# A change to a kernel

A Trainium2 kernel in raw Bass. Each change is traced through the code before it is run; then its result is given, and at the end why.

## The inputs

From the reference program:

~~~python
D_MODEL = 1024
BATCH = 1
SEQ = 512
DEPTH = 1
CTX_LEN = 256
GRID_W = 64
NORM_EPS = 1e-6
RW_HEAD = 64
RW_HEADS = D_MODEL // RW_HEAD
RW_DIM = RW_HEADS * RW_HEAD
RW_DECAY_LORA = 64
RW_AAA_LORA = 64
RW_GATE_LORA = 128
RW_GN_EPS = 64e-5
RW_COLS = 3 * RW_DIM + 2 * RW_DECAY_LORA + 2 * RW_AAA_LORA + RW_GATE_LORA
RW_SPLITS = (RW_DIM, 2 * RW_DIM, 3 * RW_DIM, 3 * RW_DIM + 2 * RW_DECAY_LORA, 3 * RW_DIM + 2 * RW_DECAY_LORA + 2 * RW_AAA_LORA)
SSM_DIM = 2 * D_MODEL
SSM_HEAD = 64
SSM_HEADS = SSM_DIM // SSM_HEAD
SSM_GROUPS = 4
SSM_HPG = SSM_HEADS // SSM_GROUPS
SSM_STATE = 128
SSM_CONV = 5
SSM_CHUNK = 128
SSM_BC = SSM_GROUPS * SSM_STATE
SSM_CONV_DIM = SSM_DIM + 2 * SSM_BC
SSM_COLS = SSM_DIM + SSM_CONV_DIM + 2 * SSM_HEADS
GATE_COLS = 2 * D_MODEL
N_IN = RW_COLS + SSM_COLS + GATE_COLS
IN_SPLITS = (RW_COLS, RW_COLS + SSM_COLS)
N_EXPERTS = 16
EXPERT_FF = 1024
EC_CAPACITY = 2
F32 = jnp.float32
DEPTH_2 = 2
N_MIXERS = 2
N_HGRN_LAYERS = DEPTH_2 // 2
def setup_inputs(seed=0):
    out = dict(first_inputs(seed))
    for name, value in second_inputs(seed + 1).items():
        if name != "x":
            out[name + "_2"] = value
    return out
def setup_inputs(seed=0):
    import zlib
    import numpy as np
    out = dict(_drawn_inputs(seed))
    spreads = {}
    factors = {'norm2_post': 8.0,
     'rw_w2': 3.039,
     'rw_a0': 3.124,
     'rw_ln_w': 6.165,
     'rw_ln_b': 5.531,
     'ssm_conv_b': 2.825,
     'ssm_d': 4.442,
     'ssm_norm': 4.393,
     'ctx_2': 3.279,
     'norm1_g_2': 4.995,
     'norm2_g_2': 2.816,
     'attn_q_gain_2': 8.0,
     'attn_k_gain_2': 8.0,
     'attn_sink_2': 8.0,
     'hgrn_o_gain_2': 8.0,
     'hgrn_lb_logits_2': 6.599,
     'ffn_conv_b_2': 8.0}
    for name, (base, spread) in spreads.items():
        noise = np.random.default_rng([zlib.crc32(name.encode()), seed]).standard_normal(out[name].shape)
        drawn = base * np.exp(spread * noise) if base else spread * noise
        out[name] = jnp.asarray(drawn.astype(out[name].dtype))
    for name, factor in factors.items():
        out[name] = (out[name] * factor).astype(out[name].dtype)
    return out
~~~

## The kernel

This version passes the check below. Parts that the changes do not touch are left out, as marked.

~~~python
from contextlib import ExitStack
import numpy as np
import concourse.bass as bass
from concourse import mybir
F32 = mybir.dt.float32
ALU = mybir.AluOpType
ACT = mybir.ActivationFunctionType
AX = mybir.AxisListType.X
P = 128
BANK = 512
class Stage(ExitStack):
    def __init__(self, nc):
        super().__init__()
        self.nc, self.sems = nc, []
    def sem(self, name):
        self.sems.append(self.nc.alloc_semaphore(name))
        return self.sems[-1]
# ... lines 18 to 25 left out
def dense(nc, name, w, x_v, out_v, k_tiles, tokens, groups, width):
# ... lines 27 to 29 left out
    half = cols // 2
    with Stage(nc) as ctx:
        sb = lambda n, shape: ctx.enter_context(nc.sbuf_tensor(f"{name}_{n}", shape, F32))
        sem = lambda n: ctx.sem(f"{name}_{n}")
# ... lines 34 to 38 left out
        w_loaded = [sem(f"w_loaded{s}") for s in range(2)]
# ... lines 40 to 45 stand in the diff
                with eng.Fori(first, pairs) as i:
                    step(i * 2, 0, i)
                    step(i * 2 + 1, 1, i)
            if odd:
                step(groups - 1, 0, pairs)
        with nc.Block() as block:
            @block.sync
            def _(sp):
                def load(g, s):
                    sp.dma_start(w_slot[s][:], w[bass.ds(g, 1)].rearrange("a p k n -> (a p) k n")).then_inc(w_loaded[s], 16)
# ... lines 56 to 63 left out
            def _(pe):
# ... lines 65 to 74 left out
                        last.then_inc(acc_ready, 1)
# ... lines 76 to 82 stand in the diff
                eng.sem_inc(evacuated[b], 1)
                each(eng, copy_out)
# ... lines 85 to 91 left out
            def _(pool):
                def store(g, s, i):
# ... lines 94 to 102 stand in the diff
CH = 128
# ... lines 104 to 107 left out
def rwkv(nc, pt, loras, params, edges, consts, ya):
    w2, a2, g2 = loras
    with Stage(nc) as ctx:
        def sb(n, shape):
            return ctx.enter_context(nc.sbuf_tensor(f"rw_{n}", shape, F32))
        def sem(n):
            return ctx.sem(f"rw_{n}")
# ... lines 115 to 117 left out
        par = sb("par", [P, 16])
# ... lines 119 to 156 left out
        outp = keff[:, 1, 0:LAT]
# ... lines 158 to 162 left out
        raw_used, cols_ready, sq_ready = sem("raw_used"), sem("cols_ready"), sem("sq_ready")
# ... lines 164 to 166 left out
        tr_ready, tr_copied = sem("tr_ready"), sem("tr_copied")
# ... lines 168 to 174 stand in the diff
        def con(ap):
# ... lines 176 to 179 left out
        with nc.Block() as block:
            @block.sync
            def _(sp):
                for dst, src in ((ident, "ident"), (mask_g, "mask_g"), (mask_l, "mask_l"), (level_t, "level_t"),
                                 (blockones, "blockones"), (keep, "keep"), (edge, None)):
                    sp.dma_start(dst[:], consts[src] if src else edges).then_inc(const_in, 16)
# ... lines 186 to 191 stand in the diff
                        sp.dma_start(dst, src).then_inc(edge_in, 16)
                with sp.Fori(0, 8) as i:
                    sp.wait_ge(raw_used, i + 1)
# ... lines 195 to 207 stand in the diff
                    dve.tensor_scalar(out, u[:, 1:PADDED - 1], c, None, ALU.mult)
                    dve.drain()
                    dve.scalar_tensor_tensor(out, u[:, 0:PADDED - 2], m0, out, ALU.mult, ALU.add)
# ... lines 211 to 216 stand in the diff
                dve.memset(tiny[:, 0:1], -1e-12)
# ... lines 218 to 232 left out
                dve.drain().then_inc(raw_used, 1)
                with dve.Fori(0, 8) as i:
# ... lines 235 to 241 left out
                    for n in range(3):
                        shift(rkv[:, n, :], raw[:, n, :], col[:, n:n + 1], par[:, 2 * n:2 * n + 1], par[:, 2 * n + 1:2 * n + 2])
                    dve.drain().then_inc(raw_used, 1)
                    dve.tensor_scalar(kk[:], rkv[:, 1, :], par[:, 10:11], None, ALU.mult)
                    dve.drain()
# ... lines 247 to 253 stand in the diff
                        dve.tensor_scalar(keff[:, d, :], aa[:, d, :], par[:, 11:12], col[:, 7:8], ALU.mult, ALU.add)
# ... lines 255 to 351 left out
            def _(act):
# ... lines 353 to 356 left out
                with act.Fori(0, 8) as i:
# ... lines 358 to 396 left out
                    act.wait_ge(red_ready, i * 3 + 3)
# ... lines 398 to 400 left out
                    act.drain().then_inc(red_done, 1)
# ... lines 402 to 406 left out
            def _(pool):
                with pool.Fori(0, 8) as i:
# ... lines 409 to 419 left out
                    for pair in range(3):
                        for lv in range(1, LEVELS + 1):
                            for q in range(2):
                                n = (pair * LEVELS + lv - 1) * 2 + q
# ... lines 424 to 436 stand in the diff
# ... lines 437 to 535 left out
                    pe.matmul(big[:, 2, :], blockones[:], ys[:, 1, :], start=True, stop=True).then_inc(red_ready, 1)
# ... lines 537 to 541 left out
def ssm(nc, pt, dt_bias, a_log, d_skip, params, consts, u_out):
    with Stage(nc) as ctx:
        def sb(n, shape):
            return ctx.enter_context(nc.sbuf_tensor(f"ss_{n}", shape, F32))
        def sem(n):
            return ctx.sem(f"ss_{n}")
# ... lines 548 to 559 left out
        par = sb("par", [P, 6, 8])
# ... lines 561 to 563 left out
        ez = sb("ez", [P, 4, LAT])
# ... lines 565 to 580 left out
# ... lines 581 to 587 stand in the diff
# ... lines 588 to 590 left out
        with nc.Block() as block:
            @block.sync
            def _(sp):
                for dst, src in ((ident[:], consts["ident"]), (tri[:], consts["tri"]), (ones[:], consts["ones"]), (bias[:], dt_bias),
# ... lines 595 to 616 stand in the diff
# ... lines 617 to 637 left out
                for c in range(6):
                    fl = lambda k: kinds[:, k, c].rearrange("p d h -> p (d h)")
# ... lines 640 to 646 stand in the diff
                    for t in range(6):
                        dve.tensor_scalar(xbc[:, t, :], raw[:, t, 0:CV_OUT], par[:, t, 0:1], None, ALU.mult)
                    for k in range(1, CONV):
                        dve.drain()
                        for t in range(6):
                            dve.scalar_tensor_tensor(xbc[:, t, :], raw[:, t, k:k + CV_OUT], par[:, t, k:k + 1], xbc[:, t, :], ALU.mult, ALU.add)
                    dve.drain().then_inc(S["raw_used"], 1)
                    dve.tensor_tensor(xbc[:], xbc[:], par[:, :, 5:6].to_broadcast([P, 6, CV_OUT]), ALU.add)
                    dve.drain().then_inc(S["conv_done"], 1)
# ... lines 656 to 671 left out
                    ns = 0
                    for d, n in steps:
                        c = ORDER[d][n]
                        if n < 5:
                            dve.tensor_tensor(heads(hf[:]), heads(h[:, n % 2]), mine[:, ETOT, c, d].unsqueeze(2).to_broadcast([P, GH, 64]), ALU.mult)
                            dve.drain()
                            dve.wait_ge(S["state_ready"], g * 10 + (ns + 1))
                            dve.tensor_tensor(h[:, (n + 1) % 2], hf[:], big[:, state_bank, :], ALU.add)
                            ns += 1
                            dve.drain().then_inc(S["h_done"], 1)
# ... lines 682 to 700 left out
                        if d == 0 and n == 5:
                            dve.memset(h[:, 0, :], 0.0)
                            dve.drain().then_inc(S["h_done"], 1)
                    dve.wait_ge(S["z_exp"], g + 1)
                    dve.tensor_tensor(z[:], z[:], ez[:], ALU.mult)
                    dve.drain()
                    dve.wait_ge(S["ty_copied"], g * 4 + 4)
                    for t in range(4):
                        dve.tensor_tensor(ez[:, t].rearrange("p (r c) -> p r c", c=GRID), yf[:, t].rearrange("p (c r) -> p r c", r=ROWS),
                                          z[:, t].rearrange("p (r c) -> p r c", c=GRID), ALU.mult)
# ... lines 711 to 716 stand in the diff
# ... lines 717 to 729 left out
# ... lines 730 to 743 stand in the diff
# ... lines 744 to 754 left out
                    for t in range(4):
                        act.wait_ge(S["ty_ready"], g * 4 + (t + 1))
                        act.copy(yf[:, t], big[:, tr_bank[t % 2], :]).then_inc(S["ty_copied"], 1)
            @block.gpsimd
            def _(pool):
                heads = lambda ap: ap.rearrange("p (h n) -> p h n", n=64)
                with pool.Fori(0, 4) as g:
# ... lines 762 to 765 left out
                    for d, n in steps:
                        c = ORDER[d][n]
                        if n < 5:
                            if ns >= 2:
                                pool.wait_ge(S["state_ready"], g * 10 + (ns - 1))
                            pool.tensor_tensor(heads(xw[:, ns % 2]), heads(xtok[:, c]), mine[:, WJ, c, d].unsqueeze(2).to_broadcast([P, GH, 64]), ALU.mult).then_inc(S["xw_done"], 1)
                            ns += 1
                        if n >= 2:
# ... lines 774 to 776 left out
                            for half in range(2):
                                b = 2 * m + half
# ... lines 779 to 784 stand in the diff
# ... lines 785 to 796 left out
                with pe.Fori(0, 4) as g:
# ... lines 798 to 821 left out
                    m = ns = 0
                    for d, n in steps:
# ... lines 824 to 836 stand in the diff
# ... lines 837 to 846 left out
                    for t in range(4):
                        if t >= 2:
                            pe.wait_ge(S["ty_copied"], g * 4 + (t - 1))
                        for c in range(4):
                            last = pe.transpose(big[:, tr_bank[t % 2], c * CH:(c + 1) * CH], ys[:, c, t * CH:(t + 1) * CH], ident[:])
                        last.then_inc(S["ty_ready"], 1)
                    pe.wait_ge(S["ty_copied"], g * 4 + 4)
# ... lines 854 to 862 left out
        def sem(n):
            return ctx.sem(f"{name}_{n}")
# ... lines 865 to 877 left out
        x_ready, scaled, h_ready, stored = sem("x_ready"), sem("scaled"), sem("h_ready"), sem("stored")
# ... lines 879 to 999 left out
        loaded, squares, square_used, rstd_done, eps_set, done, stored = (ctx.sem(f"bn_{n}") for n in (
            "loaded", "squares", "square_used", "rstd_done", "eps_set", "done", "stored"))
# ... lines 1002 to 1042 left out
        stored = [ctx.sem(f"gs_stored{s}") for s in range(2)]
# ... lines 1044 to 1075 left out
N_EXP, CAP = 16, 64
# ... lines 1077 to 1091 left out
        S = {n: ctx.sem(f"ro_{n}") for n in (
            "loaded logits maxed exped aff_done rows_ready slots_done cols_ready hot_done weighted_done ht_ready ht_copied xe_ready xe_copied sel_ready sel_copied stored").split()}
# ... lines 1094 to 1197 left out
def experts(nc, xe_in, sel_in, w1, w3, w2, out):
    with Stage(nc) as ctx:
        def sb(n, shape):
            return ctx.enter_context(nc.sbuf_tensor(f"ex_{n}", shape, F32))
        def sem(n):
            return ctx.sem(f"ex_{n}")
# ... lines 1204 to 1216 left out
        up_ready, act_done, hid_done, down_ready, ye_done = sem("up_ready"), sem("act_done"), sem("hid_done"), sem("down_ready"), sem("ye_done")
        out_ready, out_done, stored = sem("out_ready"), sem("out_done"), [sem("stored0"), sem("stored1")]
        with nc.Block() as block:
            @block.sync
            def _(sp):
                def load13(e, half):
                    for m, w in enumerate((w1, w3)):
                        sp.dma_start(w13[half][:, m], w[bass.ds(e, 1), half].rearrange("a p k n -> (a p) k n")).then_inc(w13_in[half], 16)
                def load2(e, half):
                    sp.dma_start(w2s[half][:], w2[bass.ds(e, 1), half].rearrange("a p k n -> (a p) k n")).then_inc(w2_in[half], 16)
# ... lines 1227 to 1232 left out
                with sp.Fori(1, N_EXP) as e:
                    for half in range(2):
# ... lines 1235 to 1250 stand in the diff
                                    last = pe.matmul(big[:, 2 * half + m, f * CAP:(f + 1) * CAP], w13[half][:, m, k, f * P:(f + 1) * P],
                                                     xe[:, k, bass.ds(e * CAP, CAP)], start=(k == 0), stop=(k == KD - 1))
# ... lines 1253 to 1267 stand in the diff
                    for k in range(KD):
# ... lines 1269 to 1271 left out
            def _(act):
                with act.Fori(0, N_EXP // 2) as e2:
# ... lines 1274 to 1294 stand in the diff
                        dve.drain().then_inc(hid_done, 1)
# ... lines 1296 to 1309 left out
def attention(nc, qkv, sinks, gains, consts, o_out):
    with Stage(nc) as ctx:
# ... lines 1312 to 1325 left out
        big = ctx.enter_context(nc.psum_tensor("at_big", [P, 8, 512], F32))
# ... lines 1327 to 1333 stand in the diff
            lo, hi = max(0, b - 1), min(3, b + 1)
# ... lines 1335 to 1338 left out
        with nc.Block() as block:
            @block.sync
            def _(sp):
                for dst, src in ((ident, "ident"), (blockones, "blockones"), (turn, "turn"), (cos, "cos"), (sin, "sin"), (mask, "window")):
# ... lines 1343 to 1357 stand in the diff
                dve.wait_ge(S["const_in"], 128)
                with dve.Fori(0, 4) as g:
                    dve.wait_ge(S["head_in"], g * 64 + 64)
                    dve.tensor_copy(sink4[:], sink[:, bass.ds(g * 4, 4)])
# ... lines 1362 to 1375 left out
                    def maxima(u):
# ... lines 1377 to 1379 left out
                        dve.wait_ge(S["scores"], g * NU + (u + 1))
                        if u >= 2:
                            dve.wait_ge(S["den_done"], g * NU + (u - 1))
# ... lines 1383 to 1397 left out
                    def denominators(u):
                        st_u = st[:, u % 2]
                        dve.wait_ge(S["exped"], g * NU + (u + 1))
# ... lines 1401 to 1405 left out
                    def transposed(u):
                        w = width(units[u][1]) + 256
                        dve.wait_ge(S["pt_ready"], g * NU + (u + 1))
                        dve.tensor_copy(pt_s[:, u % 2, 0:w], flat[:, 2048:2048 + w]).then_inc(S["pt_copied"], 1)
                    maxima(0)
                    for u in range(NU):
                        if u + 1 < NU:
# ... lines 1413 to 1415 left out
                            transposed(u - 1)
# ... lines 1417 to 1422 stand in the diff
                    act.activation(rstd[:], flat[:, 0:3072].rearrange("p (k n) -> p k n", k=3)[:, :, 0:TOK], ACT.Ln, scale=1.0 / HD, bias=eps[:])
# ... lines 1424 to 1427 left out
                    act.copy(vt[:].rearrange("p c n -> p (c n)"), big[:, 6, 0:384]).then_inc(S["vt_copied"], 1)
# ... lines 1429 to 1437 stand in the diff
                        w = width(b)
                        st_u, bank = st[:, u % 2], 2 * (u % 2)
                        act.wait_ge(S["maxed"], g * NU + (u + 1))
                        if u >= 2:
                            act.wait_ge(S["pt_ready"], g * NU + (u - 1))
# ... lines 1443 to 1450 left out
                    outputs(NU - 1)
            @block.gpsimd
            def _(pool):
                with pool.Fori(0, 4) as g:
                    for u in range(NU):
# ... lines 1456 to 1467 stand in the diff
# ... lines 1468 to 1477 left out
                    def scores(u):
# ... lines 1479 to 1481 left out
                        if u >= 2:
                            pe.wait_ge(S["exped"], g * NU + (u - 1))
# ... lines 1484 to 1488 left out
                    def transposes(u):
                        pe.wait_ge(S["scaled"], g * NU + (u + 1))
                        if u:
                            pe.wait_ge(S["pt_copied"], g * NU + u)
                        for k in range(width(units[u][1]) // CH + 2):
                            last = pe.transpose(flat[:, 2048 + k * CH:2048 + (k + 1) * CH], p[:, u % 2, k * CH:(k + 1) * CH], ident[:])
                        last.then_inc(S["pt_ready"], 1)
                    def values(u):
                        h, b = units[u]
                        lo, hi = window(b)
# ... lines 1499 to 1505 stand in the diff
                        last.then_inc(S["pv_ready"], 1)
                    scores(0)
                    for u in range(NU):
                        if u + 1 < NU:
# ... lines 1510 to 1514 left out
def dense_glu(nc, name, w, conv, x_t, out_t, tokens, groups):
# ... lines 1516 to 1520 left out
    with Stage(nc) as ctx:
        def sb(n, shape):
            return ctx.enter_context(nc.sbuf_tensor(f"{name}_{n}", shape, F32))
        def sem(n):
            return ctx.sem(f"{name}_{n}")
# ... lines 1526 to 1534 left out
# ... lines 1535 to 1540 stand in the diff
        def each(eng, step, first=0):
            with eng.Fori(first, pairs) as i:
# ... lines 1543 to 1546 left out
        with nc.Block() as block:
            @block.sync
            def _(sp):
                def load(g, s):
                    sp.dma_start(w_slot[s][:], w[bass.ds(g, 1)].rearrange("a p k n -> (a p) k n")).then_inc(w_loaded[s], 16)
# ... lines 1552 to 1560 left out
            def _(pe):
                pe.wait_ge(x_loaded, 32)
                def products(g, s, i):
# ... lines 1564 to 1570 stand in the diff
# ... lines 1571 to 1579 left out
# ... lines 1580 to 1607 stand in the diff
                        dve.drain()
                        dve.scalar_tensor_tensor(conved[:, c], gate[:, c, 2:2 + out_w], cp[:, c, 2:3], conved[:, c], ALU.mult, ALU.add)
                        dve.drain().then_inc(conv_done, 1)
                        dve.wait_ge(sig_done, g * 2 + (c + 1))
                        dve.tensor_tensor(conved[:, c], conved[:, c], sg[:, c], ALU.mult)
# ... lines 1613 to 1619 stand in the diff
                                if lo < hi:
                                    dve.tensor_tensor(stage[s][:, c, lo:hi], conved[:, c, lo + o:hi + o], acc_v[c][:, h, lo - h * span:hi - h * span], ALU.mult)
                        dve.drain().then_inc(value_done, 1)
                each(dve, values)
# ... lines 1624 to 1634 stand in the diff
def hgrn(nc, hp, lb_logits, gain, consts, out):
    with Stage(nc) as ctx:
# ... lines 1637 to 1656 left out
        S = {n: ctx.sem(f"hg_{n}") for n in (
            "const_in pads lb_done head_in sig_done f_done logs_done run_ready decays_done lev_right lev_left lev_exp lev_q lev_k kd_done "
            "tr_ready tr_copied pair_ready pair_done a_done st_ready st_done o_ready o_copied sum_ready rstd_done head_done stored").split()}
# ... lines 1660 to 1662 left out
        with nc.Block() as block:
            @block.sync
            def _(sp):
                for dst, src in ((ident, consts["ident"]), (ones, consts["ones"]), (keep, consts["keep"]), (masks, consts["pairs"]), (logits, lb_logits), (gains, gain)):
# ... lines 1667 to 1679 stand in the diff
            def _(act):
# ... lines 1681 to 1683 left out
                with act.Fori(0, HG) as i:
# ... lines 1685 to 1715 left out
                    act.drain().then_inc(S["o_copied"], 1)
# ... lines 1717 to 1720 left out
# ... lines 1721 to 1726 stand in the diff
# ... lines 1727 to 1732 left out
                with dve.Fori(0, HG) as i:
# ... lines 1734 to 1787 left out
                    dve.drain().then_inc(S["head_done"], 1)
# ... lines 1789 to 1808 left out
# ... lines 1809 to 1815 stand in the diff
# ... lines 1816 to 1857 left out
                    pe.wait_ge(S["o_copied"], i + 1)
# ... lines 1859 to 1867 left out
        blk,half=2<<k,1<<k
# ... lines 1869 to 1898 left out
def program(nc, a, out):
# ... lines 1900 to 1909 left out
    ya, yb_raw, yb = scratch("ya", [KD, P, LAT]), scratch("yb_raw", [16, P, LAT]), scratch("yb", [16, P, LAT])
# ... lines 1911 to 2029 left out
~~~

## The check

Each version is built for the chip and then run in the instruction-level simulator with its race detector on. The run must end, and the outputs must be finite and agree with the reference within bounds. A version can fail by a data race, a semaphore race, a deadlock, NaN or inf, wrong values, a read of memory that it has not written, or a refusal by the build. The simulator fills memory that was never written with NaN and refuses most reads of bytes that still belong to an earlier tile.

## Change 1, to the kernel above

~~~diff
--- before.py
+++ after.py
@@ -40,6 +40,7 @@
         acc_ready = sem("acc_ready")
         evacuated = [sem(f"evacuated{b}") for b in range(2)]
         stored = [sem(f"stored{s}") for s in range(2)]
+        stage_free = [sem(f"stage_free{s}") for s in range(2)]
         pairs, odd = groups // 2, groups % 2
         def each(eng, step, first=0):
             if pairs > first:
@@ -76,7 +77,7 @@
                 each(pe, products)
             def copies(eng, copy, b):
                 def copy_out(g, s, i):
-                    eng.wait_ge(stored[s], i * 16)
+                    eng.wait_ge(stage_free[s], i + 1)
                     for c in range(b, cols, 2):
                         eng.wait_ge(acc_ready, g * cols + (c + 1))
                         copy(stage[s][:, c, :].rearrange("p (h n) -> p h n", h=spans), acc[b][:, :, 0:span]).then_inc(evacuated[b], 1)
@@ -94,9 +95,11 @@
                     for b in range(2):
                         pool.wait_ge(evacuated[b], g * half + (half + 1))
                     pool.dma_start(out_v[bass.ds(g, 1), :, :, 0:tokens].rearrange("a p c t -> (a p) c t"), stage[s][:]).then_inc(stored[s], 16)
+                    pool.wait_ge(stored[s], i * 16 + 16)
+                    pool.sem_inc(stage_free[s], 1)
+                for s in range(2):
+                    pool.sem_inc(stage_free[s], 1)
                 each(pool, store)
-                for s in range(2):
-                    pool.wait_ge(stored[s], 16 * ((groups + 1 - s) // 2))
 D = 1024
 LAT, CTX = 512, 256
 TOK = LAT + CTX
@@ -168,7 +171,7 @@
         ltm_ready, t1_ready, t1_copied, xx_ready, x_updated = sem("ltm_ready"), sem("t1_ready"), sem("t1_copied"), sem("xx_ready"), sem("x_updated")
         p1_ready, rhs_done, sa_ready, sa_done = sem("p1_ready"), sem("rhs_done"), sem("sa_ready"), sem("sa_done")
         delta_ready, y_ready, state_done, y_copied = sem("delta_ready"), sem("y_ready"), sem("state_done"), sem("y_copied")
-        red_in, red_ready, red_done, tile_done, stored = sem("red_in"), sem("red_ready"), sem("red_done"), sem("tile_done"), sem("stored")
+        red_in, red_ready, red_done, tile_done, stored, out_free = sem("red_in"), sem("red_ready"), sem("red_done"), sem("tile_done"), sem("stored"), sem("out_free")
         edge_sq, edge_exp = sem("edge_sq"), sem("edge_exp")
         def lat(ap):
             return ap[:, 0:LAT].rearrange("p (c n) -> p c n", n=CH)
@@ -186,6 +189,7 @@
                 def streams(dst, row):
                     for a, b, t0 in ((1, LAT + 1, 0), (LAT + 2, PADDED - 1, LAT)):
                         yield dst[:, a:b], pt[row, :, t0:t0 + b - a] if not isinstance(row, bass.DynSlice) else pt[row, :, t0:t0 + b - a].rearrange("a p t -> (a p) t")
+                sp.sem_inc(out_free, 1)
                 sp.wait_ge(cols_ready, 1)
                 for n, row in enumerate((XW_T, XA_T, XG_T)):
                     for dst, src in list(streams(raw[:, n, :], row))[:2 - n // 2]:
@@ -195,13 +199,10 @@
                     for n, row in enumerate((R_T, K_T, V_T)):
                         for dst, src in list(streams(raw[:, n, :], bass.ds(i + row, 1)))[:1 + (n > 0)]:
                             sp.dma_start(dst, src).then_inc(tile_in, 16)
-                    sp.wait_ge(tile_done, i)
+                    sp.wait_ge(tile_done, i + 1)
                     for n, w in enumerate((w2, a2, g2)):
                         sp.dma_start(lora_w[:, n, :], w[:, bass.ds(i * P, P)]).then_inc(tile_in, 16)
                     sp.dma_start(par[:], params[bass.ds(i, 1)].rearrange("a p n -> (a p) n")).then_inc(tile_in, 16)
-                    sp.wait_ge(tile_done, i + 1)
-                    sp.dma_start(ya[bass.ds(i, 1)].rearrange("a p t -> (a p) t"), outp).then_inc(stored, 16)
-                sp.wait_ge(stored, 16 * 8)
             @block.vector
             def _(dve):
                 def shift(out, u, c, m0, m1):
@@ -211,6 +212,7 @@
                     dve.drain()
                     dve.scalar_tensor_tensor(out, u[:, 2:PADDED], m1, out, ALU.mult, ALU.add)
                     dve.drain()
+                dve.sem_inc(tile_done, 1)
                 dve.memset(raw[:], 0.0)
                 dve.memset(sig[:], 0.0)
                 dve.memset(rkv[:], 0.0)
@@ -247,7 +249,7 @@
                     dve.tensor_tensor(sq[:], kk[:], kk[:], ALU.mult)
                     dve.drain().then_inc(sq_ready, 1)
                     dve.wait_ge(exps_done, i + 1)
-                    dve.wait_ge(stored, i * 16)
+                    dve.wait_ge(out_free, i + 1)
                     for d in range(2):
                         dve.tensor_tensor_scan(run[:, d].rearrange("p c n -> p (c n)"), keep[:].rearrange("p c n -> p (c n)"),
                                                sig[:, d].rearrange("p c n -> p (c n)"), 0.0, ALU.mult, ALU.add)
@@ -424,13 +426,17 @@
                                 if n >= 2:
                                     pool.wait_ge(t1_ready, i * 36 + (n - 1))
                                 pool.tensor_tensor(pairs_of(ltm[:, q]), pairs_of(mg[:, 2 * pair + q, :, 0:CH]), level(lv), ALU.mult).then_inc(ltm_ready, 1)
+                    pool.wait_ge(tile_done, i + 2)
+                    pool.dma_start(ya[bass.ds(i, 1)].rearrange("a p t -> (a p) t"), outp).then_inc(stored, 16)
+                    pool.wait_ge(stored, i * 16 + 16)
+                    pool.sem_inc(out_free, 1)
             @block.tensor
             def _(pe):
                 pe.wait_ge(const_in, 16 * 7)
                 with pe.Fori(0, 8) as i:
                     pe.wait_ge(raw_used, i + 1)
                     pe.wait_ge(tile_in, i * 144 + 144)
-                    pe.wait_ge(tile_done, i)
+                    pe.wait_ge(tile_done, i + 1)
                     for d in range(2):
                         for m in range(2):
                             for a, b in shifted_halves:
@@ -581,7 +587,7 @@
         names = ("const_in dt_in dt_ready dtt_ready dtt_copied dta_ready cum_ready cums_done kinds_done group_in raw_used "
                  "permuted conv_done exp_done xbc_done tr_ready tr_copied cb_ready cb_done row_ready seg_done seg_exp g_done "
                  "xw_done xdt_done inter_ready intra_ready y_done state_ready h_done z_exp group_done stored pads mine_done h_zero "
-                 "ty_ready ty_copied").split()
+                 "ty_ready ty_copied out_free").split()
         S = {n: sem(n) for n in names}
         def lat_c(ap):
             return ap[..., 0:LAT].rearrange("p (c n) -> p c n", n=CH)
@@ -595,22 +601,22 @@
                                  (alog[:], a_log), (skip[:], d_skip)):
                     sp.dma_start(dst, src).then_inc(S["const_in"], 16)
                 sp.dma_start(dtf[:, 0, :], pt[DT_T, 0:64, :]).then_inc(S["dt_in"], 16)
+                sp.sem_inc(S["out_free"], 1)
                 sp.wait_ge(S["pads"], 1)
                 with sp.Fori(0, 4) as g:
-                    sp.wait_ge(S["permuted"], g)
-                    sp.wait_ge(S["raw_used"], g)
+                    sp.wait_ge(S["permuted"], g + 1)
+                    sp.wait_ge(S["raw_used"], g + 1)
                     xs_rows = [(0, 4, bass.ds(g * 4 + XBC_T, 4)), (4, 1, bass.ds(g + (XBC_T + 16), 1)), (5, 1, bass.ds(g + (XBC_T + 20), 1))]
                     for a, n, rows in xs_rows:
                         sp.dma_start(nat[:, a:a + n, :], pt[rows, :, 0:LAT].rearrange("a p t -> p a t")).then_inc(S["group_in"], 16)
                         sp.dma_start(raw[:, a:a + n, LAT + 4:LAT + 4 + CTX], pt[rows, :, LAT:TOK].rearrange("a p t -> p a t")).then_inc(S["group_in"], 16)
                     sp.dma_start(par[:], params[bass.ds(g, 1)].rearrange("a p t n -> (a p) t n")).then_inc(S["group_in"], 16)
-                    sp.wait_ge(S["group_done"], g)
+                    sp.wait_ge(S["group_done"], g + 1)
                     sp.dma_start(z[:], pt[bass.ds(g * 4 + Z_T, 4), :, 0:LAT].rearrange("a p t -> p a t")).then_inc(S["group_in"], 16)
-                    sp.wait_ge(S["group_done"], g + 1)
-                    sp.dma_start(u_out[bass.ds(g * 4, 4)].rearrange("a p t -> p a t"), ez[:]).then_inc(S["stored"], 16)
-                sp.wait_ge(S["stored"], 64)
             @block.vector
             def _(dve):
+                for n in ("raw_used", "group_done", "h_done"):
+                    dve.sem_inc(S[n], 1)
                 dve.memset(raw[:], 0.0)
                 dve.memset(one[:], 1.0)
                 dve.drain().then_inc(S["pads"], 1)
@@ -640,7 +646,7 @@
                     dve.tensor_tensor(fl(WJ), fl(WJ), fl(DT), ALU.mult)
                 dve.drain()
                 with dve.Fori(0, 4) as g:
-                    dve.wait_ge(S["permuted"], g + 1)
+                    dve.wait_ge(S["permuted"], g + 2)
                     dve.tensor_copy(mine[:].rearrange("p k c d h -> p (k c d) h"),
                                     kinds[:].rearrange("p k c d h -> p (k c d) h")[:, :, bass.ds(g * GH, GH)])
                     dve.drain().then_inc(S["mine_done"], 1)
@@ -711,6 +717,7 @@
                     dve.drain().then_inc(S["group_done"], 1)
             @block.scalar
             def _(act):
+                act.sem_inc(S["permuted"], 1)
                 act.wait_ge(S["dt_ready"], 1)
                 act.activation(dtf[:, 2, :], dtf[:, 1, :], ACT.Abs)
                 act.drain()
@@ -730,14 +737,14 @@
                 act.drain().then_inc(S["kinds_done"], 1)
                 with act.Fori(0, 4) as g:
                     act.wait_ge(S["group_in"], g * 128 + 128)
-                    act.wait_ge(S["raw_used"], g)
+                    act.wait_ge(S["raw_used"], g + 1)
                     for t in range(6):
                         act.copy(raw[:, t, 2:LAT + 2].rearrange("p (c r) -> p c r", r=ROWS), nat[:, t].rearrange("p (r c) -> p c r", c=GRID))
                     act.drain().then_inc(S["permuted"], 1)
                     act.wait_ge(S["conv_done"], g + 1)
                     act.activation(ex[:], xbc[:], ACT.Sigmoid)
                     act.drain().then_inc(S["exp_done"], 1)
-                    act.wait_ge(S["stored"], g * 16)
+                    act.wait_ge(S["out_free"], g + 1)
                     act.activation(ez[:], z[:], ACT.Sigmoid)
                     act.drain().then_inc(S["z_exp"], 1)
                     for n in range(8):
@@ -779,6 +786,10 @@
                                 pool.wait_ge(S["seg_exp"], g * 16 + (b + 1))
                                 pool.tensor_tensor(seg[:, b % 2], seg[:, b % 2], cbm[:, d, c].unsqueeze(1).to_broadcast([P, 4, CH]), ALU.mult).then_inc(S["g_done"], 1)
                             m += 1
+                    pool.wait_ge(S["group_done"], g + 2)
+                    pool.dma_start(u_out[bass.ds(g * 4, 4)].rearrange("a p t -> p a t"), ez[:]).then_inc(S["stored"], 16)
+                    pool.wait_ge(S["stored"], g * 16 + 16)
+                    pool.sem_inc(S["out_free"], 1)
             @block.tensor
             def _(pe):
                 pe.wait_ge(S["const_in"], 96)
@@ -824,13 +835,13 @@
                         c = ORDER[d][n]
                         if n < 5:
                             pe.wait_ge(S["xw_done"], g * 10 + (ns + 1))
-                            pe.wait_ge(S["h_done"], g * 11 + (ns + d))
+                            pe.wait_ge(S["h_done"], g * 11 + (ns + d + 1))
                             pe.matmul(big[:, state_bank, :], btok[:, c], xw[:, ns % 2], start=True, stop=True).then_inc(S["state_ready"], 1)
                             ns += 1
                         if n >= 2:
                             if m:
                                 pe.wait_ge(S["y_done"], g * 8 + m)
-                            pe.wait_ge(S["h_done"], g * 11 + (n + 6 * d))
+                            pe.wait_ge(S["h_done"], g * 11 + (n + 6 * d + 1))
                             pe.matmul(big[:, inter_bank, :], token_tile(xbc[:, 5], c), h[:, n % 2], start=True, stop=True).then_inc(S["inter_ready"], 1)
                             pe.wait_ge(S["xdt_done"], g * 8 + (m + 1))
                             for half in range(2):
@@ -1235,16 +1246,17 @@
                         sp.wait_ge(up_ready, e * 2 + (half - 1))
                         load13(e, half)
                     for half in range(2):
-                        sp.wait_ge(down_ready, e * 2 + (half - 1))
+                        sp.wait_ge(down_ready, e * 2 + half)
                         load2(e, half)
             @block.tensor
             def _(pe):
+                pe.sem_inc(down_ready, 1)
                 pe.wait_ge(in_, 32)
                 def expert(e2, par):
                     e = e2 * 2 + par
                     for half in range(2):
                         pe.wait_ge(w13_in[half], e * 32 + 32)
-                        pe.wait_ge(hid_done, e * 2 + (half - 0))
+                        pe.wait_ge(hid_done, e * 2 + (half + 1))
                         for m in range(2):
                             for f in range(4):
                                 for k in range(KD):
@@ -1253,15 +1265,15 @@
                         last.then_inc(up_ready, 1)
                     for half in range(2):
                         pe.wait_ge(w2_in[half], e * 16 + 16)
-                        pe.wait_ge(hid_done, e * 2 + 3)
-                        pe.wait_ge(ye_done, e * 2 + half)
+                        pe.wait_ge(hid_done, e * 2 + 4)
+                        pe.wait_ge(ye_done, e * 2 + (half + 1))
                         for k in range(KD):
                             last = pe.matmul(big[64 * par:64 * par + 64, 4 + half, :], hid[:, k], w2s[half][:, k], start=(k == 0), stop=(k == KD - 1))
                         last.then_inc(down_ready, 1)
                 with pe.Fori(0, N_EXP // 2) as e2:
                     expert(e2, 0)
                     expert(e2, 1)
-                pe.wait_ge(ye_done, 2 * N_EXP + 1)
+                pe.wait_ge(ye_done, 2 * N_EXP + 2)
                 for d in range(KD):
                     if d >= 2:
                         pe.wait_ge(out_done, d - 1)
@@ -1274,21 +1286,21 @@
                     for par in range(2):
                         for half in range(2):
                             act.wait_ge(up_ready, e2 * 4 + (2 * par + half + 1))
-                            act.wait_ge(hid_done, e2 * 4 + (2 * par + half))
+                            act.wait_ge(hid_done, e2 * 4 + (2 * par + half + 1))
                             act.activation(sg[:, half], big[:, 2 * half, 0:4 * CAP], ACT.Sigmoid).then_inc(act_done, 1)
                         for half in range(2):
-                            act.wait_ge(down_ready, e2 * 4 + (2 * par + half + 1))
+                            act.wait_ge(down_ready, e2 * 4 + (2 * par + half + 2))
                             rows = slice(64 * par, 64 * par + 64)
                             act.copy(ye[rows, bass.ds(e2, 1), half * 512:half * 512 + 512].rearrange("p a n -> p (a n)"), big[rows, 4 + half, :]).then_inc(ye_done, 1)
             @block.vector
             def _(dve):
-                dve.nop().then_inc(hid_done, 1)
-                dve.nop().then_inc(ye_done, 1)
+                dve.sem_inc(hid_done, 2)
+                dve.sem_inc(ye_done, 2)
                 with dve.Fori(0, N_EXP) as e:
                     for half in range(2):
                         dve.wait_ge(act_done, e * 2 + (half + 1))
                         if half == 0:
-                            dve.wait_ge(down_ready, e * 2)
+                            dve.wait_ge(down_ready, e * 2 + 1)
                         dve.tensor_tensor(sg[:, half], sg[:, half], big[:, 2 * half, 0:4 * CAP], ALU.mult)
                         dve.drain()
                         dve.tensor_tensor(hid[:, 4 * half:4 * half + 4].rearrange("p k n -> p (k n)"), sg[:, half], big[:, 2 * half + 1, 0:4 * CAP], ALU.mult)
@@ -1327,7 +1339,7 @@
         flat = big[:].rearrange("p b n -> p (b n)")
         S = {n: ctx.sem(f"at_{n}") for n in (
             "const_in head_in squares sums_ready rstd_done normed turned roped vt_ready vt_copied sinks_done scores maxed exped den_done scaled "
-            "pt_ready pt_copied pv_ready o_copied stored").split()}
+            "pt_ready pt_copied pv_ready o_copied stored out_free").split()}
         units = [(h, b) for h in range(4) for b in range(6)]
         NU = len(units)
         def window(b):
@@ -1343,15 +1355,13 @@
                     sp.dma_start(dst[:], consts[src]).then_inc(S["const_in"], 16)
                 sp.dma_start(sink[:], sinks).then_inc(S["const_in"], 16)
                 sp.dma_start(gain[:], gains).then_inc(S["const_in"], 16)
+                sp.sem_inc(S["out_free"], 1)
                 with sp.Fori(0, 4) as g:
-                    sp.wait_ge(S["pv_ready"], g * NU)
+                    sp.wait_ge(S["pv_ready"], g * NU + 1)
                     sp.dma_start(x[:, 0:2], qkv[bass.ds(g * 256, 256), :].rearrange("(a p) t -> p a t", p=P)).then_inc(S["head_in"], 16)
                     for half in range(2):
                         sp.dma_start(x[64 * half:64 * half + 64, 2], qkv[bass.ds(g * 64 + 1024, 64), :]).then_inc(S["head_in"], 16)
                     sp.dma_start(v[:], qkv[bass.ds(g * 64 + 1280, 64), :]).then_inc(S["head_in"], 16)
-                    sp.wait_ge(S["o_copied"], g * NU + NU)
-                    sp.dma_start(o_out[bass.ds(g * 256, 256), :].rearrange("(a p) t -> p a t", p=P), o[:]).then_inc(S["stored"], 16)
-                sp.wait_ge(S["stored"], 64)
             @block.vector
             def _(dve):
                 dve.memset(eps[:], 1e-6)
@@ -1417,6 +1427,7 @@
                     transposed(NU - 1)
             @block.scalar
             def _(act):
+                act.sem_inc(S["o_copied"], 1)
                 act.wait_ge(S["const_in"], 128)
                 with act.Fori(0, 4) as g:
                     act.wait_ge(S["sums_ready"], g + 1)
@@ -1429,9 +1440,9 @@
                     def outputs(u):
                         h, b = units[u]
                         rows = slice(64 * (h % 2), 64 * (h % 2) + 64)
-                        act.wait_ge(S["pv_ready"], g * NU + (u + 1))
+                        act.wait_ge(S["pv_ready"], g * NU + (u + 2))
                         if u == 0:
-                            act.wait_ge(S["stored"], g * 16)
+                            act.wait_ge(S["out_free"], g + 1)
                         act.copy(o[rows, h // 2, b * CH:(b + 1) * CH], big[rows, 6 + u % 2, 0:CH]).then_inc(S["o_copied"], 1)
                     for u in range(NU):
                         h, b = units[u]
@@ -1456,12 +1467,17 @@
                         w = width(units[u][1]) + 256
                         pool.wait_ge(S["den_done"], g * NU + (u + 1))
                         pool.tensor_tensor(p[:, u % 2, 0:w], p[:, u % 2, 0:w], st[:, u % 2, 7:8].to_broadcast([P, w]), ALU.mult).then_inc(S["scaled"], 1)
+                    pool.wait_ge(S["o_copied"], g * NU + (NU + 1))
+                    pool.dma_start(o_out[bass.ds(g * 256, 256), :].rearrange("(a p) t -> p a t", p=P), o[:]).then_inc(S["stored"], 16)
+                    pool.wait_ge(S["stored"], g * 16 + 16)
+                    pool.sem_inc(S["out_free"], 1)
             @block.tensor
             def _(pe):
+                pe.sem_inc(S["pv_ready"], 1)
                 pe.wait_ge(S["const_in"], 128)
                 with pe.Fori(0, 4) as g:
                     pe.wait_ge(S["squares"], g + 1)
-                    pe.wait_ge(S["o_copied"], g * NU)
+                    pe.wait_ge(S["o_copied"], g * NU + 1)
                     for k in range(3):
                         for a, b in ((0, LAT), (LAT, TOK)):
                             last = pe.matmul(flat[:, 1024 * k + a:1024 * k + b], blockones[:], sq[:, k, a:b], start=True, stop=True)
@@ -1499,7 +1515,7 @@
                         tiles = list(range(lo, hi + 1)) + [4, 5]
                         pe.wait_ge(S["pt_copied"], g * NU + (u + 1))
                         if u >= 2:
-                            pe.wait_ge(S["o_copied"], g * NU + (u - 1))
+                            pe.wait_ge(S["o_copied"], g * NU + u)
                         out = big[64 * (h % 2):64 * (h % 2) + 64, 6 + u % 2, 0:CH]
                         for k, t in enumerate(tiles):
                             last = pe.matmul(out, vt[:, t], pt_s[:, u % 2, k * CH:(k + 1) * CH], start=(k == 0), stop=(k == len(tiles) - 1))
@@ -1535,6 +1551,7 @@
         gate_ready, value_ready, gate_done, conv_done, sig_done, value_done = (sem(n) for n in (
             "gate_ready", "value_ready", "gate_done", "conv_done", "sig_done", "value_done"))
         stored = [sem(f"stored{s}") for s in range(2)]
+        stage_free = [sem(f"stage_free{s}") for s in range(2)]
         out_v = out_t.rearrange("(g c p) t -> g p c t", p=P, c=2)
         pairs, odd = groups // 2, groups % 2
         pieces = [(0, LAT, 0)] + ([(LAT, TOK, 1)] if tokens > LAT else [])
@@ -1564,7 +1581,7 @@
                     pe.wait_ge(w_loaded[s], i * 16 + 16)
                     for c in range(2):
                         for bank, col, freed, ready in ((acc[c], 2 * c, gate_done, gate_ready), (acc_v[c], 2 * c + 1, value_done, value_ready)):
-                            pe.wait_ge(freed, g * 2 + c)
+                            pe.wait_ge(freed, g * 2 + (c + 1))
                             for k in range(k_tiles):
                                 for h in range(spans):
                                     last = pe.matmul(bank[:, h, 0:span], w_slot[s][:, k, col * P:(col + 1) * P],
@@ -1580,28 +1597,28 @@
             @block.scalar
             def _(act):
                 act.wait_ge(pads, 1)
-                act.nop().then_inc(gate_done, 1)
+                act.sem_inc(gate_done, 2)
                 def gates(g, s, i):
                     for c in range(2):
                         act.wait_ge(gate_ready, g * 2 + (c + 1))
-                        act.wait_ge(conv_done, g * 2 + c)
+                        act.wait_ge(conv_done, g * 2 + (c + 1))
                         copy_spans(act, c)
                         act.drain().then_inc(gate_done, 1)
-                        act.wait_ge(conv_done, g * 2 + (c + 2))
+                        act.wait_ge(conv_done, g * 2 + (c + 3))
                         act.activation(sg[:, c], conved[:, c], ACT.Sigmoid).then_inc(sig_done, 1)
                 each(act, gates)
             @block.vector
             def _(dve):
                 dve.memset(gate[:], 0.0)
                 dve.drain().then_inc(pads, 1)
-                dve.nop().then_inc(conv_done, 1)
-                dve.nop().then_inc(value_done, 1)
+                dve.sem_inc(conv_done, 2)
+                dve.sem_inc(value_done, 2)
                 dve.wait_ge(x_loaded, 32)
                 def values(g, s, i):
                     dve.tensor_copy(cp[:], cpar[:, bass.ds(g * 2, 2), :])
                     dve.drain()
                     for c in range(2):
-                        dve.wait_ge(gate_done, g * 2 + (c + 2))
+                        dve.wait_ge(gate_done, g * 2 + (c + 3))
                         dve.tensor_scalar(conved[:, c], gate[:, c, 0:out_w], cp[:, c, 0:1], cp[:, c, 3:4], ALU.mult, ALU.add)
                         dve.drain()
                         dve.scalar_tensor_tensor(conved[:, c], gate[:, c, 1:1 + out_w], cp[:, c, 1:2], conved[:, c], ALU.mult, ALU.add)
@@ -1613,7 +1630,7 @@
                         dve.drain()
                         dve.wait_ge(value_ready, g * 2 + (c + 1))
                         if c == 0:
-                            dve.wait_ge(stored[s], i * 16)
+                            dve.wait_ge(stage_free[s], i + 1)
                         for h in range(spans):
                             for a, b, o in pieces:
                                 lo, hi = max(a, h * span), min(b, (h + 1) * span)
@@ -1624,11 +1641,13 @@
             @block.gpsimd
             def _(pool):
                 def store(g, s, i):
-                    pool.wait_ge(value_done, g * 2 + 3)
+                    pool.wait_ge(value_done, g * 2 + 4)
                     pool.dma_start(out_v[bass.ds(g, 1), :, :, 0:tokens].rearrange("a p c t -> (a p) c t"), stage[s][:]).then_inc(stored[s], 16)
+                    pool.wait_ge(stored[s], i * 16 + 16)
+                    pool.sem_inc(stage_free[s], 1)
+                for s in range(2):
+                    pool.sem_inc(stage_free[s], 1)
                 each(pool, store)
-                for s in range(2):
-                    pool.wait_ge(stored[s], 16 * ((groups + 1 - s) // 2))
 HG = 8
 F_T, I_T, Q_T, G_T = 0, 16, 24, 32
 HALVES = (64, 32, 16, 8, 4, 2, 1)
@@ -1667,13 +1686,13 @@
                     sp.dma_start(dst[:], src).then_inc(S["const_in"], 16)
                 tile = lambda row, n: hp[bass.ds(row, 1), :, 0:n].rearrange("a p t -> (a p) t")
                 with sp.Fori(0, HG) as i:
-                    sp.wait_ge(S["head_done"], i)
+                    sp.wait_ge(S["head_done"], i + 1)
                     for d in range(2):
                         sp.dma_start(f[:, d], tile(i + (F_T + 8 * d), TOK)).then_inc(S["head_in"], 16)
                     sp.dma_start(v[:], tile(i + I_T, TOK)).then_inc(S["head_in"], 16)
                     sp.dma_start(q[:], tile(i + Q_T, LAT)).then_inc(S["head_in"], 16)
                     sp.dma_start(gate[:], tile(i + G_T, LAT)).then_inc(S["head_in"], 16)
-                    sp.wait_ge(S["head_done"], i + 1)
+                    sp.wait_ge(S["head_done"], i + 2)
                     sp.dma_start(out[bass.ds(i, 1)].rearrange("a p t -> (a p) t"), o[:]).then_inc(S["stored"], 16)
                 sp.wait_ge(S["stored"], 16 * HG)
             @block.scalar
@@ -1721,6 +1740,7 @@
                     act.drain().then_inc(S["rstd_done"], 1)
             @block.vector
             def _(dve):
+                dve.sem_inc(S["head_done"], 1)
                 dve.memset(g[:], 0.0)
                 dve.memset(eps[:], 1e-6)
                 dve.memset(state[:], 0.0)
@@ -1809,7 +1829,7 @@
             def _(pe):
                 pe.wait_ge(S["const_in"], 96)
                 with pe.Fori(0, HG) as i:
-                    pe.wait_ge(S["head_done"], i)
+                    pe.wait_ge(S["head_done"], i + 1)
                     pe.wait_ge(S["kd_done"], i + 1)
                     for n in range(5):
                         if n >= 2:
~~~

### Trace

1. Hunks in order, no judgement.
- dense: new `stage_free[s]`. Copies wait on it, and Pool seeds it and raises it after each store lands. The final `stored` waits go.
- rwkv: new `out_free`, and `tile_done` seeded with 1 by Vector. The `ya` store moves from SP to Pool, and SP loses its end-of-body wait on `tile_done` i + 1.
- ssm: `out_free` is new. `raw_used`, `group_done` and `h_done` are seeded by Vector and `permuted` by Scalar. The `u_out` store moves to Pool, and SP loses its end-of-body wait on `group_done`.
- experts: `down_ready` seeded with 1; `hid_done` and `ye_done` seeded with 2 instead of 1. Thresholds rise.
- attention: `pv_ready` and `o_copied` seeded with 1, `out_free` new, the `o_out` store moves to Pool.
- dense_glu: `gate_done`, `conv_done` and `value_done` seeded with 2; `stage_free` new.
- hgrn: `head_done` seeded with 1, three waits on SP and one on TensorE raised by 1.

2. dense, `eng.wait_ge(stage_free[s], i + 1)`. The seeds give 1 per slot before `each(pool, store)`. Trip i = 0 passes on the seed. Trip i = 1 needs 2, which comes after `pool.wait_ge(stored[s], i * 16 + 16)` with i = 0, that is 16, the full landing of the store. The odd last group uses slot 0 with i = pairs and needs pairs + 1: one seed plus pairs stores of slot 0. Each store also waits on its own landing, so the removed tail waits are covered.

3. rwkv, `tile_done`. The seed is 1 and each tile adds one (the increment itself is in a left-out part). SP's `lora_w` and `par` loads at trip i wait for i + 1, meaning i finished tiles, as before. Pool waits i + 2, meaning tile i finished, then stores `outp`. Vector's `dve.wait_ge(out_free, i + 1)` passes at i = 0 only on SP's seed. Can Pool's increment stand in for SP's? Pool reaches it after `tile_done` 2, which Vector gives after passing `out_free` 1, so the order of increments is fixed.

4. rwkv, the removed SP wait. Raw loads of tile i + 1 formerly came after tile i ended. Now only `sp.wait_ge(raw_used, i + 1)` holds them. At trip 1 that is 2: the pre-loop increment plus the drain after the three `shift` calls. The shifts are the printed readers of `raw`. `par` is read later (`par[:, 10:11]`, `par[:, 11:12]`), but its load still sits behind `tile_done`. `tile_in` counts 5 + 3 + 1 = 9 transfers, 144 per tile, matching the TensorE wait. Whether anything else views `raw` is in left-out lines.

5. ssm, the seeded counts. `raw_used` is 1 before group 0 and 2 after its convolution drain. `permuted` is 1, then 2 after group 0's copy. Vector's `permuted` g + 2 means this group's copy, and Scalar's `raw_used` g + 1 means g previous groups. `h_done` keeps 11 per group with base 1, and both TensorE thresholds rise by 1. These carry the same meaning as before.

6. ssm, what the removed SP wait protected. Formerly SP ended trip g with `sp.wait_ge(S["group_done"], g + 1)`, so every load of the next trip followed the whole group. Now trip g ends with the `z` load, gated by `group_done` g + 1 with a seed of 1, meaning only g groups finished. For g = 0 that passes at once. SP then enters trip 1 and waits `permuted` >= 2 and `raw_used` >= 2. It issues `nat`, `raw` and then `sp.dma_start(par[:], params[bass.ds(g, 1)]...)`. The `group_done` wait comes after that line and now guards only `z`.

7. Are all three targets free at `raw_used` 2?
- `nat` is read by Scalar's copies, drained into `permuted`. Closed.
- `raw` is read by `tensor_scalar` and `scalar_tensor_tensor`, drained into `raw_used`. Closed.
- `par` is read by those same instructions in columns 0 to 4, and then once more. After `dve.drain().then_inc(S["raw_used"], 1)` comes `dve.tensor_tensor(xbc[:], xbc[:], par[:, :, 5:6].to_broadcast([P, 6, CV_OUT]), ALU.add)`.

That last read follows the very increment that releases SP. Its completion is published only by `conv_done`, which SP does not wait on.

8. Is there another path from that add to the DMA? `permuted` for group 0 was given before the convolution. `raw_used` 2 precedes the add. `group_done` at SP's latest passed wait is 1, the seed. The six transfers ahead of the `par` load carry no wait. Being on the same queue gives no ordering against Vector anyway, since engines synchronise only through semaphores, as the Trainium skill's architecture overview says. So group 1's parameters can land in `par[:, :, 5]` while the add for group 0 reads it. The same holds at trips 2 and 3. The old `group_done` wait was the only closing line, and it is gone.

9. ssm remaining: `ez`. Pool waits `group_done` g + 2, stores, waits 16(g + 1), then raises `out_free`. Scalar rewrites `ez` after `out_free` g + 1. `group_in` is 8 transfers, 128 per group, and next-group increments come only after Scalar passed g * 128 + 128 and gave `permuted`. No fault there.

10. experts. `hid_done` is 2 + 2(e + 1) = 2e + 4 after expert e, the down product's threshold. `ye_done` ends at 2 + 32 = 2 * N_EXP + 2. `down_ready`: SP needs e * 2 + half against a seed of 1, the old e * 2 + half - 1. Scalar's first copy needs 2, the seed plus one product. No cycle appears.

11. attention. TensorE waits `o_copied` g * 24 + 1, and Pool g * 24 + 25, all 24 copies. `x` and `v` reload at `pv_ready` g * 24 + 1, after the last value product of the previous group, which depends on all earlier uses printed. Scalar's `out_free` g + 1 protects `o`.

12. dense_glu and hgrn. `gate_done` seed 2: TensorE c = 0 needs 1, c = 1 needs 2, and Vector's first needs 3, one real copy. `value_done` needs 4 for group 0's store, the seed plus both columns. hgrn's SP store at i + 2 means head i done, and its store stays on SP. All three match the old offsets.

13. Weighing. No deadlock or count mismatch shows, and data addresses and operands of the moved stores are ordinary SBUF to DRAM transfers. The one fault found is the unordered `par` reload in `ssm` against the bias add that follows `raw_used`. The missing order exists on every schedule, and the add covers a large tile, so real overlap is plausible too. The forecast is that the race detector reports a write to `ss_par` by SP's DMA against Vector's read, before any value comparison.

Verdict before the run: it fails with a data race (chance of passing: 5 in 100).

### Result

The version failed with a data race.

~~~text
RaceCondition: Single-core race (core 0)
WRITE(ss_par) without proper synchronization with prior op READ(ss_par) which is DVE instruction #1768, but this WRITE is only synchronized with DVE instructions through #1767. The current op is SDMA packets on HWDGE queue of SP (qSPDynamicHW) engines 0,1,2,3,4,5,6,7,8,9,10,11,12,13,14,15 (#175 on engine 0).
Prior Instruction I-3969 : DVE TensorTensor out=[dt.float32@ss_xbc_set:[[4620, 128], [1, 4620]]] in=[dt.float32@ss_xbc_set:[[4620, 128], [1, 4620]], dt.float32@ss_par_set+5:[[48, 128], [8, 6], [0, 770]]] op=AluOpType.add 
Current Instruction I-3855 :  SP DMACopy out=[dt.float32@ss_par_set:[[48, 128], [1, 48]], R64[SP_bcreg0_lo:SP_bcreg0_hi]] in=[dt.float32@in_ssm_params_set:R[SP_tmp_3853][[48, 128], [1, 48]], R64[SP_bcreg0_lo:SP_bcreg0_hi]] queue=qSPDynamicHW mode=Copy oob_is_err=True cce_op=AluOpType.bypass single_packet=False ant_dge_precooked=True  update:S[ss_group_in]+=16
~~~

## Trying a fix

Steps 6 to 8 found this fault. SP's DMACopy I-3855 writes `ss_par` unordered against I-3969, DVE's add (#1768) reading column 5; SP is synchronized with DVE only through #1767. The `par` load must wait for that read; `group_done`, already awaited before `z`, supplies it without a new count.

~~~diff
--- before.py
+++ after.py
@@ -611,6 +611,6 @@
                         sp.dma_start(nat[:, a:a + n, :], pt[rows, :, 0:LAT].rearrange("a p t -> p a t")).then_inc(S["group_in"], 16)
                         sp.dma_start(raw[:, a:a + n, LAT + 4:LAT + 4 + CTX], pt[rows, :, LAT:TOK].rearrange("a p t -> p a t")).then_inc(S["group_in"], 16)
+                    sp.wait_ge(S["group_done"], g + 1)
                     sp.dma_start(par[:], params[bass.ds(g, 1)].rearrange("a p t n -> (a p) t n")).then_inc(S["group_in"], 16)
-                    sp.wait_ge(S["group_done"], g + 1)
                     sp.dma_start(z[:], pt[bass.ds(g * 4 + Z_T, 4), :, 0:LAT].rearrange("a p t -> p a t")).then_inc(S["group_in"], 16)
             @block.vector
~~~

`group_done` g + 1 means the seed plus g finished groups, and Vector gives each after its bias add, so the reload follows the read. `group_in` keeps 128 per group, and the first trip passes on the seed. `z` already waited there, so no new cycle arises. The early `nat` and `raw` loads remain, as does rwkv's early `raw` load; a second fault there, in a left-out reader, is the main risk. Chance of passing: 86 in 100.

The patched version passed the check.

The pass confirms that the moved wait cures the race: Vector raises `group_done` after the add. Nothing was switched off, and the patched version was not run on a chip. It gives up the overlap of the `par` reload with the rest of the previous group, while `nat` and `raw` still load early. Another place to mend is a wait on `conv_done` for `g` before the `par` load, which the run did not test.

## Why change 1 failed

Before the change, the end-of-body `sp.wait_ge(S["group_done"], g + 1)` protected the `par` read, and it left together with the store. The rule comes from the code and the Trainium skill's architecture overview: engines are ordered only by semaphores, and unsynchronised access to one memory is a real hazard.

A chip could compute wrong values. The add covers 6 × 770 = 4620 elements per partition, about 4.8 µs at one element per cycle and 0.96 GHz, so the next group's biases could land before or during it. Whether they do land so early was not tried on a chip.

The trace in hindsight. The forecast was right, and by the real cause. Steps 6 to 8 decided it, by listing what the removed wait protected and then finding the `par` read after the `raw_used` increment.

Step 1 is false in one count, "three waits on SP and one on TensorE raised by 1". The `hgrn` hunks raise two on SP (`i` to `i + 1`, `i + 1` to `i + 2`) and one on TensorE. Nothing rested on it. Step 7 overstates that the add is published "only by `conv_done`": Vector's later `group_done` increment also follows the add, and the repair relies on it. What holds is that no value SP had waited for before the `par` load covers the add.

Step 3 leans on left-out `tile_done` increments, step 4 on unseen users of `raw`, and step 11 on unseen readers of `x` and `v`. The patched version differs from the failing one only in the place of the `ssm` wait, so its pass settles those doubts for the checker. The trace named no second fault, and the run showed none.

To carry over. When a store and its wait leave a loader's loop, list every buffer that the next trip reloads and find its last read. Check that the remaining semaphore is raised after that read, since a name such as `raw_used` may cover `raw` but not `par`.
